# A change to a kernel

A Trainium2 kernel in Tile. Each change is traced through the code before it is run; then its result is given, and at the end why.

## The inputs

From the reference program:

~~~python
D_MODEL = 2048
BATCH = 1
SEQ = 512
DEPTH = 2
N_MIXERS = 2
NORM_EPS = 1e-6
ATT_HEADS = 16
ATT_HEAD_DIM = 128
ATT_WIDTH = ATT_HEADS * ATT_HEAD_DIM
IDX_HEADS = 16
IDX_HEAD_DIM = 64
TOPK_MAX = 256
Q_BLOCK = 128
A_IN = 4 * ATT_WIDTH + IDX_HEADS * IDX_HEAD_DIM + IDX_HEAD_DIM + IDX_HEADS
REL_BUCKETS = 32
REL_MAX_DIST = 128
SSM_EXPAND = 2
SSM_INNER = SSM_EXPAND * D_MODEL
SSM_HEAD_DIM = 64
SSM_HEADS = SSM_INNER // SSM_HEAD_DIM
SSM_GROUPS = 8
SSM_STATE = 128
SSM_CONV = 4
SSM_CHUNK = 128
SSM_CONV_CH = SSM_INNER + 2 * SSM_GROUPS * SSM_STATE
B_IN = SSM_INNER + SSM_CONV_CH + SSM_HEADS
N_A_LAYERS = (DEPTH + N_MIXERS - 1) // N_MIXERS
N_B_LAYERS = DEPTH // N_MIXERS
kernel_name = "hybrid_dsa_ssd_interleaved"
_drawn_inputs = setup_inputs
def setup_inputs(seed: int = 0) -> dict:
    key = jax.random.key(seed)
    ks = jax.random.split(key, 16)
    f32 = jnp.float32
    x = jax.random.normal(ks[0], (BATCH, SEQ, D_MODEL), f32)
    norm_w = 1.0 + 0.02 * jax.random.normal(ks[1], (DEPTH, D_MODEL), f32)
    a_w_in = jax.random.normal(ks[2], (N_A_LAYERS, D_MODEL, A_IN), f32) * D_MODEL ** -0.5
    a_w_out = jax.random.normal(ks[3], (N_A_LAYERS, ATT_WIDTH, D_MODEL), f32) * ATT_WIDTH ** -0.5
    rel_bias = 0.5 * jax.random.normal(ks[4], (REL_BUCKETS, ATT_HEADS), f32)
    b_w_in = jax.random.normal(ks[5], (N_B_LAYERS, D_MODEL, B_IN), f32) * D_MODEL ** -0.5
    b_conv_w = jax.random.normal(ks[6], (N_B_LAYERS, SSM_CONV, SSM_CONV_CH), f32) * SSM_CONV ** -0.5
    b_conv_b = 0.01 * jax.random.normal(ks[7], (N_B_LAYERS, SSM_CONV_CH), f32)
    dt0 = jnp.exp(jax.random.uniform(ks[8], (N_B_LAYERS, SSM_HEADS), f32,
                                     math.log(1e-3), math.log(1e-1)))
    b_dt_bias = dt0 + jnp.log(-jnp.expm1(-dt0))
    b_a_log = jnp.log(jax.random.uniform(ks[9], (N_B_LAYERS, SSM_HEADS), f32, 1.0, 16.0))
    b_d = 1.0 + 0.1 * jax.random.normal(ks[10], (N_B_LAYERS, SSM_HEADS), f32)
    b_norm_w = 1.0 + 0.02 * jax.random.normal(ks[11], (N_B_LAYERS, SSM_INNER), f32)
    b_w_out = jax.random.normal(ks[12], (N_B_LAYERS, SSM_INNER, D_MODEL), f32) * SSM_INNER ** -0.5
    final_norm_w = 1.0 + 0.02 * jax.random.normal(ks[13], (D_MODEL,), f32)
    return {"x": x, "norm_w": norm_w, "a_w_in": a_w_in, "a_w_out": a_w_out, "rel_bias": rel_bias,
            "b_w_in": b_w_in, "b_conv_w": b_conv_w, "b_conv_b": b_conv_b, "b_dt_bias": b_dt_bias,
            "b_a_log": b_a_log, "b_d": b_d, "b_norm_w": b_norm_w, "b_w_out": b_w_out,
            "final_norm_w": final_norm_w}
def setup_inputs(seed=0):
    import zlib
    import numpy as np
    out = dict(_drawn_inputs(seed))
    spreads = {}
    factors = {'b_conv_b': 5.589, 'b_norm_w': 4.043, 'final_norm_w': 2.774}
    for name, (base, spread) in spreads.items():
        noise = np.random.default_rng([zlib.crc32(name.encode()), seed]).standard_normal(out[name].shape)
        drawn = base * np.exp(spread * noise) if base else spread * noise
        out[name] = __import__('jax').numpy.asarray(drawn.astype(out[name].dtype))
    for name, factor in factors.items():
        out[name] = (out[name] * factor).astype(out[name].dtype)
    return out
~~~

## The kernel

This version passes the check below. Parts that the changes do not touch are left out, as marked.

~~~python
import math
from contextlib import ExitStack
import numpy as np
import concourse.bass as bass
import concourse.tile as tile
from concourse import mybir
from concourse._compat import with_exitstack
F32 = mybir.dt.float32
F32R = mybir.dt.float32r
AF = mybir.ActivationFunctionType
ALU = mybir.AluOpType
AX = mybir.AxisListType.X
P = 128
S = 512
D = 2048
KD = D // P
NB = S // P
HA = 16
HI = 64
TOPK = 128
EPS = 1e-6
INNER = 4096
KI = INNER // P
HB = 64
G = 8
STATE = 128
LEAD = 3
HOP = 2
WARM = 14
NEG = -1e30
FILL = -1e37
GONE = -3e38
C_NW0, C_NW1, C_FW, C_BNW, C_CW, C_CB, C_D = 0, 16, 32, 48, 80, 272, 320
NCOLS = 352
@with_exitstack
def kernel_body(
    ctx: ExitStack,
    tc: tile.TileContext,
    xT: bass.AP,
    wa: bass.AP,
    wav: bass.AP,
    wai: bass.AP,
    wao: bass.AP,
    wb: bass.AP,
    wbd: bass.AP,
    wbo: bass.AP,
    cols_in: bass.AP,
    heads_in: bass.AP,
    rel_in: bass.AP,
    onehot_in: bass.AP,
    outT: bass.AP,
):
    nc = tc.nc
    ve, sc, te, gp, sy = nc.vector, nc.scalar, nc.tensor, nc.gpsimd, nc.sync
    const = ctx.enter_context(tc.tile_pool(name="const", bufs=1))
    raw_pool = ctx.enter_context(tc.tile_pool(name="raw", bufs=3))
    slots = ctx.enter_context(tc.tile_pool(name="slots", bufs=86))
    small = ctx.enter_context(tc.tile_pool(name="small", bufs=24))
    banks = ctx.enter_context(tc.tile_pool(name="banks", bufs=8, space=bass.MemoryType.PSUM))
    dram = ctx.enter_context(tc.tile_pool(name="dram", bufs=1, space=bass.MemoryType.DRAM))
    ctx.enter_context(tc.manual_schedule())
    def T(name, dt=F32):
        return slots.tile([P, S], dt, tag="u", name=name)
    def SM(name, n=4):
        return small.tile([P, 4], F32, tag="sm", name=name)[:, :n]
    def PS(name):
        return banks.tile([P, S], F32, tag="s", name=name)
    def f(ap):
        return ap.bitcast(F32)
    def mul(out, a, b):
        ve.tensor_tensor(out=out, in0=a, in1=b, op=ALU.mult)
    def add(out, a, b):
        ve.tensor_tensor(out=out, in0=a, in1=b, op=ALU.add)
    def sub(out, a, b):
        ve.tensor_tensor(out=out, in0=a, in1=b, op=ALU.subtract)
    def split(hi, lo, src):
        sc.copy(out=hi, in_=src)
        yield HOP
        sub(lo, src, f(hi))
    def split_scaled(name, src, col):
        hi, lo = T(name + "h", F32R), T(name + "l", F32R)
        sc.activation(out=hi, in_=src, func=AF.Copy, scale=col)
        yield HOP
        ve.scalar_tensor_tensor(out=lo, in0=src, scalar=col, in1=f(hi), op0=ALU.mult, op1=ALU.subtract)
        return hi, lo
    ones = const.tile([P, P], F32, name="ones")
    ve.memset(ones, 1.0)
    warm = PS("warm")
    for _ in range(WARM):
        te.matmul(warm[:, :P], ones, ones, start=True, stop=True)
    def keep_warm(n):
        w = PS("warm")
        for _ in range(n):
            te.matmul(w[:, :P], ones, ones, start=True, stop=True)
    cols = const.tile([P, NCOLS], F32, name="cols")
    heads = const.tile([HB, 2], F32, name="heads")
    nw0 = const.tile([P, KD], F32, name="nw0")
    sy.dma_start(out=nw0, in_=cols_in[:, C_NW0:C_NW1])
    def cols_load():
        sy.dma_start(out=cols, in_=cols_in)
        ve.tensor_scalar(out=cols[:, C_CW:C_D], in0=cols[:, C_CW:C_D], scalar1=0.5, scalar2=None, op0=ALU.mult)
    def col(base, k):
        if base == C_NW0:
            return nw0[:, k : k + 1]
        return cols[:, base + k : base + k + 1]
    ident = const.tile([P, P], F32, name="ident")
    tri = const.tile([P, P], F32, name="tri")
    cmax = const.tile([P, P], F32, name="cmax")
    m0 = const.tile([P, P], F32, name="m0")
    ve.memset(cmax, 3e38)
    ve.memset(m0, 0.0)
    gp.affine_select(out=ident, in_=ones, pattern=[[1, P]], compare_op=ALU.is_equal, fill=0.0,
                     base=0, channel_multiplier=-1)
    gp.affine_select(out=tri, in_=ones, pattern=[[1, P]], compare_op=ALU.is_ge, fill=0.0,
                     base=0, channel_multiplier=-1)
    gp.affine_select(out=cmax, in_=cmax, pattern=[[-1, P]], compare_op=ALU.is_ge, fill=FILL,
                     base=0, channel_multiplier=1)
    gp.affine_select(out=m0, in_=m0, pattern=[[-1, P]], compare_op=ALU.is_ge, fill=NEG,
                     base=0, channel_multiplier=1)
    rbc = const.tile([P, S], F32, name="rbc")
    rcol = const.tile([P, 4], F32, name="rcol")
    sc.copy(out=rcol, in_=ones[:, :4])
    qscale = const.tile([P, 4], F32, name="qscale")
    iwc = const.tile([P, NB, HA], F32, name="iwc")
    dt_tok = const.tile([P, NB, HB], F32, name="dt_tok")
    aloc = const.tile([P, NB, HB], F32, name="aloc")
    dtd = const.tile([P, 2, HB], F32, name="dtd")
    negA = const.tile([HB, 1], F32, name="negA")
    threads = []
    now = [0]
    def spawn(gen, delay=1):
        threads.append([now[0] + delay, gen])
    def run(gen):
        if gen is not None:
            spawn(gen, 0)
            step_threads()
    def step_threads():
        for th in list(threads):
            while th[0] <= now[0]:
                try:
                    th[0] = now[0] + max(next(th[1]) or 1, 1)
                except StopIteration:
                    threads.remove(th)
                    break
    class Dense:
        def __init__(self, src, ncol, nk, operand, evac, t0=0, t1=S, packed=False, early=None,
                     order=None, keep=(), given=None):
            self.order = list(order or range(nk // 4))
            self.keep, self.given = keep, given
            self.src, self.ncol, self.nk, self.operand, self.evac = src, ncol, nk, operand, evac
            self.t0, self.t1, self.packed, self.early = t0, t1, packed, early
            self.raw = {}
            self.w = {}
        def load(self, c, eng=sy):
            r = raw_pool.tile([P, 16 * P], F32, tag="raw", name="raw")
            src = self.src if self.nk == 16 else self.src[c]
            eng.dma_start(out=r[:, : 16 * self.ncol], in_=src.rearrange("p k j -> p (k j)"))
            n = 4 * self.ncol
            for u in range(4):
                self.raw[4 * c + u] = r[:, u * n : (u + 1) * n]
        def load_unit(self, u, eng):
            r = T("rawu")
            eng.dma_start(out=r, in_=self.src[:, 4 * u : 4 * u + 4].rearrange("p k j -> p (k j)"))
            self.raw[u] = r
        def split_hi(self, u):
            n = 4 * self.ncol
            if self.given and u in self.given.keep:
                return
            if self.packed:
                w = T("wp", F32R).rearrange("p (k j) -> p k j", k=4)
                self.w[u] = [w[:, :, : self.ncol], w[:, :, self.ncol : 2 * self.ncol], w[:, :, : 2 * self.ncol]]
            else:
                self.w[u] = [T(nm, F32R)[:, :n].rearrange("p (k j) -> p k j", k=4) for nm in ("wh", "wl")]
            sc.copy(out=self.w[u][0], in_=self.raw[u].rearrange("p (k j) -> p k j", k=4))
        def split_lo(self, u):
            if self.given and u in self.given.keep:
                return
            hi, lo = self.w[u][:2]
            sub(lo, self.raw.pop(u).rearrange("p (k j) -> p k j", k=4), f(hi))
        def mm(self, u, kk):
            first = u == self.order[0] and kk == 0
            if first:
                self.acc = PS("acc")
            ts, m = slice(self.t0, self.t1), self.ncol
            out = self.acc[:, : self.t1 - self.t0]
            held = self.given.w if self.given and u in self.given.keep else self.w
            w = [a[:, kk] for a in held[u]]
            k = 4 * u + kk
            xh, xl = self.operand(k)
            last = u == self.order[-1] and kk == 3
            if self.packed:
                te.matmul(out[: 2 * m], w[2], xh[:, ts], start=first, stop=last, skip_group_check=True)
                te.matmul(out[:m], w[0], xl[:, ts], start=False, stop=last, skip_group_check=True)
            else:
                te.matmul(out[:m], w[0], xh[:, ts], start=first, stop=False)
                te.matmul(out[:m], w[0], xl[:, ts], start=False, stop=False)
                te.matmul(out[:m], w[1], xh[:, ts], start=False, stop=last)
            if kk == 3 and u not in self.keep:
                del held[u]
            if last:
                run(self.evac(out if self.packed else out[:m]))
    class TokenMajor:
        given, early = None, None
        def __init__(self, src, operand, evac):
            self.src, self.operand, self.evac, self.nk = src, operand, evac, 64
            self.raw, self.w = {}, {}
        def load(self, c, eng=sy):
            r = raw_pool.tile([P, 16 * P], F32, tag="raw", name="raw")
            eng.dma_start(out=r, in_=self.src[c].rearrange("p k j -> p (k j)"))
            for u in range(4):
                self.raw[4 * c + u] = r[:, u * S : (u + 1) * S]
        def split_hi(self, u):
            self.w[u] = [T("wh", F32R), T("wl", F32R)]
            sc.copy(out=self.w[u][0], in_=self.raw[u])
        def split_lo(self, u):
            sub(self.w[u][1], self.raw.pop(u), f(self.w[u][0]))
        def mm(self, u, b):
            if u == 0 and b == 0:
                self.acc = [PS("acc") for _ in range(NB)]
            wh, wl = self.w[u]
            xh, xl = self.operand(u)
            bs, out = slice(b * P, (b + 1) * P), self.acc[b]
            te.matmul(out, xh[:, bs], wh, start=u == 0, stop=False)
            te.matmul(out, xh[:, bs], wl, start=False, stop=False)
            te.matmul(out, xl[:, bs], wh, start=False, stop=u == 15)
            if b == NB - 1:
                del self.w[u]
            if u == 15:
                run(self.evac(out, b))
    tiles = []
    units = []
    hooks = {}
    def dense(src, ncol, nk, operand, evac, **kw):
        d = Dense(src, ncol, nk, operand, evac, **kw)
        tiles.append(d)
        if d.early is None:
            for u in d.order:
                units.append((d, u))
        return d
    def at_unit(idx, fn):
        hooks.setdefault(idx, []).append(fn)
    def rms_chain(acc, count, want_cols, done):
        ss = PS("ss")
        for b in range(NB):
            te.matmul(ss[:, b : b + 1], acc[:, b * P : (b + 1) * P], ones[:, 0:1], start=True, stop=True)
        r = yield from rsqrt_cols(ss[:, :4], count)
        yield 4
        bc = PS("bc")
        for b in range(NB):
            te.matmul(bc[:, b * P : (b + 1) * P], r[:, b : b + 1].to_broadcast([P, P]), ident,
                      start=True, stop=True)
        ve.tensor_copy(out=rbc, in_=bc)
        if want_cols:
# ... lines 254 to 256 left out
    def rsqrt_cols(ss, count):
        n = ss.shape[1]
        v, r, t = SM("v", n), SM("r", n), SM("t", n)
        ve.tensor_scalar(out=v, in0=ss, scalar1=1.0 / count, scalar2=EPS, op0=ALU.mult, op1=ALU.add)
        sc.activation(out=t, in_=v, func=AF.Sqrt)
        yield HOP
        ve.reciprocal(out=r, in_=t)
        mul(t, r, r)
        ve.scalar_tensor_tensor(out=t, in0=t, scalar=-0.5, in1=v, op0=ALU.mult, op1=ALU.mult)
        ve.scalar_tensor_tensor(out=r, in0=t, scalar=1.5, in1=r, op0=ALU.add, op1=ALU.mult)
        return r
    class SquareSum:
        def __init__(self):
            self.acc = None
        def push(self, x):
            q = T("sq")
            sc.activation(out=q, in_=x, func=AF.Square)
            yield HOP
            if self.acc is None:
                self.acc = q
            else:
                add(self.acc, self.acc, q)
    xf, xhl = {}, {}
    def load_x(k, eng):
        xf[k] = T("x")
        eng.dma_start(out=xf[k], in_=xT[k])
    def prep_x(k):
        xhl[k] = yield from split_scaled("x", xf[k], col(C_NW0, k))
    opA = lambda k: xhl[k]
    sum0 = SquareSum()
    def square_x():
        for k in range(KD):
            yield from sum0.push(xf.pop(k))
            yield 1
        yield 4
        yield from rms_chain(sum0.acc, D, True, after_rms0)
    def after_rms0():
        ve.tensor_scalar(out=qscale, in0=rcol, scalar1=P ** -0.5, scalar2=None, op0=ALU.mult)
    bias_scr = dram.tile([HA, P * 385], F32, name="bias_scr")
    def bias_setup():
        rel, oh = T("rel"), T("oh")
        sy.dma_start(out=rel[:32, :HA], in_=rel_in)
        sy.dma_start(out=oh[:32, :384], in_=onehot_in)
        yield 16
        r = PS("r")
        te.matmul(r[:HA, :384], rel[:32, :HA], oh[:32, :384], start=True, stop=True)
        rs, c0 = T("rs"), SM("c0", 1)
        ve.tensor_copy(out=c0[:HA], in_=r[:HA, 0:1])
        ve.tensor_scalar(out=rs[:HA, :384], in0=r[:HA, :384], scalar1=c0[:HA], scalar2=None, op0=ALU.subtract)
        dst = bias_scr.rearrange("h (p m) -> h p m", m=385)[:, :, 0:384]
        sy.dma_start(out=dst, in_=rs[:HA, None, :384].to_broadcast([HA, P, 384]))
    def bias_load(h):
        b = T("bias")
        src = bias_scr[h : h + 1, 127 : 127 + P * 384]
        src = src.rearrange("o (p m) -> (o p) m", m=384)[:, 0:256]
        sy.dma_start(out=b[:, :256], in_=src)
        return b[:, :256]
    iqhl = {}
    ikhl = []
    score = {}
    sel = {}
    def evac_iq(t):
        def go(ps):
            a, b = T("iqa", F32R), T("iqb", F32R)
            for q, h, l in ((a, slice(0, HI), slice(HI, P)), (b, slice(HI, P), slice(0, HI))):
                sc.copy(out=q[h, :384], in_=ps[h])
                yield HOP
                sub(q[l, :384], ps[h], f(q[h, :384]))
            iqhl[t] = (a, b)
        return go
    def evac_idx(ps):
        ik, iw = T("ik"), T("iw")
        mul(ik[:HI], ps[:HI], rbc[:HI])
        mul(iw[HI : HI + HA], ps[HI : HI + HA], rbc[HI : HI + HA])
        hi, la, lb = T("ikh", F32R), T("ikla", F32R), T("iklb", F32R)
        ve.memset(f(la[HI:]), 0.0)
        ve.memset(f(lb[:HI]), 0.0)
        yield 1
        yield from split(hi[:HI], la[:HI], ik[:HI])
        sy.dma_start(out=f(hi[HI:]), in_=f(hi[:HI]))
        sy.dma_start(out=f(lb[HI:]), in_=f(la[:HI]))
        ikhl.extend([hi, la, lb])
        spawn(index_thread(iw), 14)
    def index_thread(iw):
        pt = PS("iwt")
        for b in range(NB):
            te.transpose(pt[:, b * HA : (b + 1) * HA], iw[HI : HI + HA, b * P : (b + 1) * P],
                         ident[HI : HI + HA, HI : HI + HA])
        ve.tensor_tensor(out=iwc, in0=pt[:, : NB * HA].rearrange("p (b h) -> p b h", h=HA),
                         in1=rcol[:, :, None].to_broadcast([P, NB, HA]), op=ALU.mult)
        ve.tensor_scalar(out=iwc, in0=iwc, scalar1=(HA * HI) ** -0.5, scalar2=None, op0=ALU.mult)
        yield 1
        hi, *los = ikhl
        for i in range(1, NB):
            w = (i + 1) * P
            s = T("score")
            score[i] = s
            for h in range(HA):
                q = iqhl[h // 2][h % 2]
                qs = slice((i - 1) * P, i * P)
                ps = PS("dots")
                te.matmul(ps[:, :w], q[:, qs], hi[:, :w], start=True, stop=False)
                te.matmul(ps[:, :w], q[:, qs], los[h % 2][:, :w], start=False, stop=True)
                rl = T("relu")
                yield 1
                sc.activation(out=rl[:, :w], in_=ps[:, :w], func=AF.Relu)
                yield HOP
                if h == 0:
                    ve.tensor_scalar(out=s[:, :w], in0=rl[:, :w], scalar1=iwc[:, i, h : h + 1], scalar2=None,
                                     op0=ALU.mult)
                else:
                    ve.scalar_tensor_tensor(out=s[:, :w], in0=rl[:, :w], scalar=iwc[:, i, h : h + 1],
                                            in1=s[:, :w], op0=ALU.mult, op1=ALU.add)
            dg = s[:, i * P : w]
            ve.tensor_tensor(out=dg, in0=dg, in1=cmax, op=ALU.min)
            spawn(topk_thread(i, w))
        iqhl.clear()
        ikhl.clear()
    def topk_thread(i, w):
        s = score.pop(i)
        for r in range(TOPK // 8):
            m8 = small.tile([P, 8], F32, tag="m8", name="m8")
            ve.max(out=m8, in_=s[:, :w])
            ve.match_replace(out=s[:, :w], in_to_replace=m8, in_values=s[:, :w], imm_value=GONE)
            yield i + 1
        ve.tensor_scalar(out=s[:, :w], in0=s[:, :w], scalar1=-2e38, scalar2=NEG, op0=ALU.is_gt, op1=ALU.mult)
        sel[i] = s
    silu_g, o_wait, og, oghl = {}, {}, {}, {}
    qhl, khl, vhl, bias_t = {}, {}, {}, {}
    def silu_from(ps, out):
        zr, t = T("zr"), T("th")
        ve.scalar_tensor_tensor(out=zr, in0=ps, scalar=0.5, in1=rbc, op0=ALU.mult, op1=ALU.mult)
        yield 1
        sc.activation(out=t, in_=zr, func=AF.Tanh)
        yield HOP
        ve.scalar_tensor_tensor(out=out, in0=t, scalar=1.0, in1=zr, op0=ALU.add, op1=ALU.mult)
    def evac_g(h):
        def go(ps):
            s = T("silug")
            yield from silu_from(ps, s)
            if h in o_wait:
                o = o_wait.pop(h)
                mul(o, o, s)
                og[h] = o
            else:
                silu_g[h] = s
        return go
    def evac_q(h):
        def go(ps):
            hi, lo = T("qh", F32R), T("ql", F32R)
            bias_t[h] = bias_load(h)
            yield from split(hi, lo, ps)
            qhl[h] = (hi, lo)
        return go
    def evac_k(h):
        def go(ps):
            kf, hi, lo = T("kf"), T("kh", F32R), T("kl", F32R)
            mul(kf, ps, rbc)
            yield 1
            yield from split(hi, lo, kf)
            khl[h] = (hi, lo)
            spawn(head_thread(h), 3)
        return go
    def evac_v(grp):
        def go(ps, b):
            hi, lo = T("vh", F32R), T("vl", F32R)
            vhl[grp, b] = (hi, lo)
            sc.activation(out=hi, in_=ps, func=AF.Copy, scale=rcol[:, b : b + 1])
            yield HOP
            ve.scalar_tensor_tensor(out=lo, in0=ps, scalar=rcol[:, b : b + 1], in1=f(hi), op0=ALU.mult,
                                    op1=ALU.subtract)
        return go
# ... lines 429 to 498 left out
    def og_convert_thread():
        for h in range(HA):
            while h not in og:
                yield 1
            x = og.pop(h)
            hi, lo = T("ogh", F32R), T("ogl", F32R)
            yield from split(hi, lo, x)
            oghl[h] = (hi, lo)
        sel.clear()
    x1_scr = dram.tile([KD, P, S], F32, name="x1_scr")
    xres, x1hl = {}, {}
    sum1 = SquareSum()
    def res_load(src, j):
        xres[j] = T("xres")
        sy.dma_start(out=xres[j], in_=src[j])
    def evac_oa(j):
        def go(ps):
            x1 = xres.pop(j)
            add(x1, x1, ps)
            sy.dma_start(out=x1_scr[j], in_=x1)
            if j + 2 < KD:
                res_load(xT, j + 2)
            if j < KD - 1:
                yield 1
            x1hl[j] = yield from split_scaled("x1", x1, col(C_NW1, j))
            yield from sum1.push(x1)
            if j == KD - 1:
                oghl.clear()
                spawn(rms_chain(sum1.acc, D, False, None), 8)
        return go
    r_scr = dram.tile([HB, 768], F32, name="r_scr")
    dt_ready = [False]
    def evac_dt(ps):
        H = slice(0, HB)
        v, v2 = T("dtv")[H], T("dtl")[H]
        sc.copy(out=v2, in_=ps[HB:])
# ... lines 535 to 538 left out
        ve.tensor_scalar(out=v, in0=v, scalar1=heads[:, 0:1], scalar2=None, op0=ALU.add)
        a, u, z, w, pz = T("a")[H], T("uu")[H], T("z")[H], T("w")[H], T("pz")[H]
        yield 1
        sc.activation(out=a, in_=v, func=AF.Abs)
        yield 1
        sc.activation(out=u, in_=a, func=AF.Exp, scale=-1.0)
        yield HOP
        ve.tensor_scalar(out=z, in0=u, scalar1=2.0, scalar2=None, op0=ALU.add)
# ... lines 547 to 553 left out
        ve.tensor_scalar(out=pz, in0=w, scalar1=1.0 / 15, scalar2=1.0 / 13, op0=ALU.mult, op1=ALU.add)
# ... lines 555 to 559 left out
        ve.tensor_scalar(out=v, in0=v, scalar1=0.0, scalar2=None, op0=ALU.max)
        yield 3
        dt = T("dt")[H]
        ve.scalar_tensor_tensor(out=dt, in0=pz, scalar=2.0, in1=v, op0=ALU.mult, op1=ALU.add)
        sc.activation(out=negA, in_=heads[:, 1:2], func=AF.Exp)
        yield HOP
        ve.tensor_scalar(out=negA, in0=negA, scalar1=-1.0, scalar2=None, op0=ALU.mult)
        ad, one = a, u
        ve.tensor_scalar(out=ad, in0=dt, scalar1=negA, scalar2=None, op0=ALU.mult)
# ... lines 569 to 579 left out
        for o, src in ((0, r0[:, : 2 * P]), (256, r2[:, : 2 * P]), (512, r1[:, :P]), (640, r3[:, :P])):
# ... lines 581 to 587 left out
        ve.tensor_copy(out=dt_tok, in_=pt[:, :256].rearrange("p (c h) -> p c h", h=HB))
        ve.tensor_copy(out=aloc, in_=pt[:, 256:].rearrange("p (c h) -> p c h", h=HB))
# ... lines 590 to 594 left out
        ve.tensor_tensor(out=dtd, in0=end[:, : 2 * HB].rearrange("p (c h) -> p c h", h=HB), in1=aloc[:, :2],
                         op=ALU.subtract)
        yield 1
        sc.activation(out=dtd, in_=dtd, func=AF.Exp)
        yield HOP
        ve.tensor_tensor(out=dtd, in0=dtd, in1=dt_tok[:, :2], op=ALU.mult)
# ... lines 601 to 608 left out
        sc.activation(out=hh, in_=rw, func=AF.Identity, scale=col(C_CW, 4 * ct + 3), bias=col(C_CB, ct))
# ... lines 610 to 615 left out
        sc.activation(out=t, in_=hh, func=AF.Tanh)
        yield HOP
        ve.scalar_tensor_tensor(out=out, in0=t, scalar=1.0, in1=hh, op0=ALU.add, op1=ALU.mult)
    def evac_bc(g, which):
        def go(ps):
            v = T("bcv")
            yield from conv_silu(ps, (KI if which is bhl else KI + G) + g, v)
            hi, lo = T("bch", F32R), T("bcl", F32R)
            yield 1
            yield from split(hi, lo, v)
            which[g] = (hi, lo, v)
            if which is chl:
                spawn(cb_thread(g), 11)
        return go
    def cb_thread(g):
        bh, bl, bv = bhl.pop(g)
        ch, cl, _ = chl.pop(g)
# ... lines 633 to 645 left out
        cut = lambda a: a.rearrange("p (e l) -> p e l", l=P)
        tri2 = tri[:, None, :].to_broadcast([P, 2, P])
        ve.tensor_tensor(out=cut(cba)[:, 0:4:2], in0=cut(pa)[:, 0:4:2], in1=tri2, op=ALU.mult)
        sc.copy(out=cut(cba)[:, 1:4:2], in_=cut(pa)[:, 1:4:2])
        yield 1
        ve.tensor_tensor(out=cut(cbb)[:, :2], in0=cut(pb)[:, :2], in1=tri2, op=ALU.mult)
        bth, btl = T("bth", F32R)[:, :256], T("btl", F32R)[:, :256]
        yield from split(bth, btl, pb[:, 256:])
        cbt[g] = [cba[:, :256], cba[:, 256:], cbb[:, :256]]
        state_in[g] = (bth, btl, ch, cl)
    def evac_x(p):
        def go(ps):
            v = T("xs")
            yield from conv_silu(ps, p, v)
            xs[p] = v
        return go
    def evac_z(p):
        def go(ps):
            v = T("zs")
            yield from silu_from(ps, v)
            zs[p] = v
            yield from try_yg(p)
        return go
    yg_scr = dram.tile([KI, P, S], F32, name="yg_scr")
    sum2 = SquareSum()
    SPILL = 24
    def try_yg(p):
        if p in zs and p in yy:
            y = yy.pop(p)
            mul(y, y, zs.pop(p))
            if p < SPILL:
                sy.dma_start(out=yg_scr[p], in_=y)
                yg[p] = None
            else:
                yg[p] = y
            yield 1
            yield from sum2.push(y)
    def bc_load(p):
        ts = []
        for m in range(3):
            t = T("bc")
            src = r_scr[2 * p : 2 * p + 2, 256 * m : 256 * (m + 1)]
            sy.dma_start(out=t.rearrange("p (e l) -> p e l", e=2), in_=src[None].to_broadcast([P, 2, 256]))
            ts.append(t)
        bcl[p] = ts
    heads2 = lambda a: a.rearrange("p (c e d) -> p c e d", e=2, d=64)
    def xdt_make(p, d2):
        ps = PS("xst")
        for c in range(NB):
            te.transpose(ps[:, c * P : (c + 1) * P], xs[p][:, c * P : (c + 1) * P], ident)
        v = T("xdt")
        hs = slice(2 * p, 2 * p + 2)
        yield 2
        ve.tensor_tensor(out=heads2(v), in0=heads2(ps), in1=dt_tok[:, :, hs, None].to_broadcast([P, NB, 2, 64]),
                         op=ALU.mult)
        ve.tensor_tensor(out=heads2(d2), in0=heads2(ps[:, :256]),
                         in1=dtd[:, :, hs, None].to_broadcast([P, 2, 2, 64]), op=ALU.mult)
        yield 1
        st = [T("xdhl", F32R) for _ in range(2)]
        parts = [a.rearrange("p (c x d) -> p c x d", x=4, d=64) for a in st]
        highs, lows = (slice(0, 4, 3), slice(0, 2)), (slice(1, 3), slice(2, 4))
        for c in range(2):
            sc.copy(out=parts[c][:, :, highs[c]], in_=heads2(v)[:, c:4:2])
        yield HOP
        for c in range(2):
            sub(parts[c][:, :, lows[c]], heads2(v)[:, c:4:2], f(parts[c][:, :, highs[c]]))
        xdt[p] = st
    def pairs_thread(p):
        bth, btl, ch, cl = state_in[p // 4]
        d2 = T("xd2")
        for e in range(2):
            yield from xdt_make(p + e, d2[:, 256 * e : 256 * e + 256])
        hi, lo = T("xd2h", F32R), T("xd2l", F32R)
        yield from split(hi, lo, d2)
        yield 8
        st = PS("st")[:, :256]
        blk = lambda a, s: a.rearrange("p (e c d) -> p c e d", e=2, c=2)[:, s]
        for s in range(2):
            ss = slice(s * P, (s + 1) * P)
            te.matmul(st, bth[:, ss], blk(hi, s), start=s == 0, stop=False)
            te.matmul(st, bth[:, ss], blk(lo, s), start=False, stop=False)
            te.matmul(st, btl[:, ss], blk(hi, s), start=False, stop=s == 1)
        sh, sl = T("sth", F32R)[:, :256], T("stl", F32R)[:, :256]
        yield 2
        yield from split(sh, sl, st)
        yield 5
        yo = PS("yo")
        for e in range(2):
            o, es = yo[:, 256 * e : 256 * e + 256], slice(e * P, (e + 1) * P)
            te.matmul(o, sh[:, es], ch[:, 256:], start=True, stop=False)
            te.matmul(o, sh[:, es], cl[:, 256:], start=False, stop=False)
            te.matmul(o, sl[:, es], ch[:, 256:], start=False, stop=True)
        t = T("yo")
        yield 2
        sc.copy(out=t, in_=yo)
        for e in range(2):
            yoff[p + e] = t[:, 256 * e : 256 * e + 256]
    BLOCK = (0, 2, None)
    def m_make(p, m):
# ... lines 745 to 747 left out
        if m == 1:
            ex = T("ex")[:, :256]
            for e in range(2):
                r = slice(64 * e, 64 * e + 64)
                sc.activation(out=ex[r], in_=t3[r, e], func=AF.Exp)
            decay[p] = ex
            yield 1
        for e in range(2):
            parts = ((0, 256, BLOCK[m]),) if m < 2 else ((0, P, 1), (P, 256, 3))
            for a, b, s in parts:
                sc.activation(out=t3[:, e, a:b], in_=t3[:, e, a:b], func=AF.Relu, scale=-1.0,
                              bias=aloc[:, s, 2 * p + e : 2 * p + e + 1])
            yield 1
        sc.activation(out=t, in_=t, func=AF.Exp, scale=-1.0)
        yield HOP
        ve.tensor_tensor(out=t3, in0=t3, in1=cb[:, None, :].to_broadcast([P, 2, 256]), op=ALU.mult)
        hi, lo = T("mh", F32R), T("ml", F32R)
        yield 1
        yield from split(hi, lo, t)
        yield 8
        while m_next[0] != (p, m):
            yield 1
        yield from m_mul(p, m, hi, lo)
    m_tiles = {}
    m_next = [(0, 0)]
    def m_mul(p, m, hi, lo):
        m_next[0] = (p, m + 1) if m < 2 else (p + 1, 0)
        m_tiles.setdefault(p, []).append((hi, lo))
        if m == 2:
            tiles_m = m_tiles.pop(p)
            ys, yc = [PS("y0"), PS("y1")], PS("yc")
            stat = lambda s, n: xdt[p][s % 2][:, 256 * (s // 2) + P * n : 256 * (s // 2) + P * (n + 1)]
            two = lambda a: a.rearrange("p (e l) -> p e l", e=2)
            for s, (hi, lo) in zip((0, 2), tiles_m):
                for e in range(2):
                    x = stat(s, e)
                    out = ys[e][:, 128 * s : 128 * s + 256]
                    te.matmul(out, x, hi[:, 256 * e : 256 * e + 256], start=s == 0, stop=False, skip_group_check=True)
                    te.matmul(out, x, lo[:, 256 * e : 256 * e + 256], start=False, stop=True, skip_group_check=True)
            hi, lo = tiles_m[2]
            for i, s in enumerate((1, 3)):
                ls, out = slice(i * P, (i + 1) * P), two(yc[:, 256 * i : 256 * i + 256])
                te.matmul(out, stat(s, 0), two(hi)[:, :, ls], start=i == 0, stop=False, skip_group_check=True)
                te.matmul(out, stat(s, 0), two(lo)[:, :, ls], start=False, stop=False, skip_group_check=True)
                te.matmul(out, stat(s, 1), two(hi)[:, :, ls], start=False, stop=i == 1, skip_group_check=True)
            v = T("yy")
            while p not in yoff:
                yield 1
            x = xs.pop(p)
            late = slice(256, 512)
            t = yoff.pop(p)
            mul(t, t, decay.pop(p))
            yield 2
            odd = lambda a: a.rearrange("p (c h l) -> p c h l", h=2, l=P)
            for e in range(2):
                r, q = slice(64 * e, 64 * e + 64), slice(64 - 64 * e, 128 - 64 * e)
                ve.scalar_tensor_tensor(out=v[r], in0=x[r], scalar=col(C_D, p)[r], in1=ys[e][r],
                                        op0=ALU.mult, op1=ALU.add)
                yield 1
                add(v[r], v[r], ys[e][q])
                yield 1
                add(odd(v[r])[:, :, 1], odd(v[r])[:, :, 1], odd(yc[r])[:, :, e])
            add(v[:, late], v[:, late], t)
            yield 1
            yy[p] = v
            xdt.pop(p)
            bcl.pop(p)
            yield from try_yg(p)
    PACE = 11
    def ssd_thread():
        while not dt_ready[0]:
            yield 1
        bc_load(0)
        due = 0
        for p in range(KI):
            if p % 2 == 0 and p not in started:
                while p + 1 not in xs or p // 4 not in state_in:
                    yield 1
                started.add(p)
                spawn(pairs_thread(p), 0)
            if p + 1 < KI:
                bc_load(p + 1)
            while p not in xdt:
                yield 1
            for m in range(3):
# ... lines 833 to 836 left out
                if p % 2 == 1 and m == 0 and p + 2 in xs and p + 1 < KI and (p + 1) // 4 in state_in:
                    started.add(p + 1)
                    spawn(pairs_thread(p + 1), 0)
            if p % 4 == 3 and p // 4 > 0:
                cbt.pop(p // 4 - 1)
                state_in.pop(p // 4 - 1)
    started = set()
    opO = lambda k: yghl[k]
    ygr = {}
    def yg_reload(p):
        if yg[p] is None:
            ygr[p] = T("ygr")
            sy.dma_start(out=ygr[p], in_=yg_scr[p])
        else:
            ygr[p] = yg[p]
    def yg_convert(p):
        yghl[p] = yield from split_scaled("yg", ygr.pop(p), col(C_BNW, p))
    x2 = {}
    sum3 = SquareSum()
    def residual_ob(t, ps, j, ts):
        mul(t, ps, rbc[:, ts])
        add(t, t, xres[j][:, ts])
    def evac_ob(j):
        def go(ps):
            t = PS("x2p") if j >= KD - 5 else T("x2")
            residual_ob(t, ps, j, slice(0, S))
            del xres[j]
            if j + 2 < KD:
                res_load(x1_scr, j + 2)
            yield 1
            yield from sum3.push(t)
            sc.activation(out=t, in_=t, func=AF.Copy, scale=col(C_FW, j))
            x2[j] = t
        return go
    def evac_last(half):
        def go(ps):
            j = KD - 1
            ts = slice(256 * half, 256 * half + 256)
            if half == 0:
                x2[j] = T("x2")
            t = x2[j][:, ts]
            residual_ob(t, ps, j, ts)
            q = T("sq")[:, :256]
            sc.activation(out=q, in_=t, func=AF.Square)
            sc.activation(out=t, in_=t, func=AF.Copy, scale=col(C_FW, j))
            yield HOP if half else 6
            ss = PS("ss")
            for sq, base in ((sum3.acc, ts.start), (q, 0)):
                if half and sq is q:
                    keep_warm(4)
                for b in range(2):
                    te.matmul(ss[:, b : b + 1], sq[:, base + b * P : base + (b + 1) * P], ones[:, 0:1],
                              start=sq is sum3.acc and b == 0, stop=sq is q, skip_group_check=True)
            if half:
                keep_warm(4)
            r = yield from rsqrt_cols(ss[:, :2], D)
            yield 1 if half else 6
            bc = PS("bc")
            for b in range(2):
                te.matmul(bc[:, b * P : (b + 1) * P], r[:, b : b + 1].to_broadcast([P, P]), ident,
                          start=True, stop=True)
            rf = T("rf")[:, :256]
            if not half:
                sc.copy(out=rf, in_=bc[:, :256])
                yield 1
            for j in range(0, KD, 2):
                o = T("out")
                for e in range(2):
                    mul(o[:, 256 * e : 256 * e + 256], x2[j + e][:, ts],
                        bc[:, :256] if half and j + e < KD - 5 else rf)
                if half and j == 0:
                    sc.copy(out=rf, in_=bc[:, :256])
                sy.dma_start(out=outT[j : j + 2, :, ts].rearrange("j p l -> p j l"),
                             in_=o.rearrange("p (j l) -> p j l", j=2))
                yield 1 if half else 2
        return go
    def mark():
        return len(units)
    EARLY_TILES = 5
    for t in range(8):
        dense(wa[t], P, 16, opA, evac_iq(t), t0=P, early=t if t < EARLY_TILES else None)
        if t == EARLY_TILES - 1:
            for u in range(4):
                for d in tiles:
                    units.append((d, u))
    dense(wai, 80, 16, opA, evac_idx)
    for h in range(12):
        dense(wa[8 + h], P, 16, opA, evac_g(h))
    for h in range(HA):
        if h % 4 == 0:
            d = TokenMajor(wav[h // 4], opA, evac_v(h // 4))
            tiles.append(d)
            for u in range(16):
                units.append((d, u))
        dense(wa[24 + 2 * h], P, 16, opA, evac_q(h))
        dense(wa[25 + 2 * h], P, 16, opA, evac_k(h))
    u_fill_a = mark()
    for h in range(12, HA):
        dense(wa[8 + h], P, 16, opA, evac_g(h))
    u_out_a = mark()
    for j in range(KD):
        dense(wao[j], P, 16, lambda k: oghl[k], evac_oa(j))
    u_b = mark()
    dense(wbd, HB, 16, opB, evac_dt, packed=True)
    zi = 0
    for g in range(G):
        dense(wb[KI + KI + g], P, 16, opB, evac_bc(g, bhl))
        dense(wb[KI + KI + G + g], P, 16, opB, evac_bc(g, chl))
        for q in range(4):
            dense(wb[KI + 4 * g + q], P, 16, opB, evac_x(4 * g + q))
        for _ in range(3):
            dense(wb[zi], P, 16, opB, evac_z(zi))
            zi += 1
    u_fill_b = mark()
    while zi < KI:
        dense(wb[zi], P, 16, opB, evac_z(zi))
        zi += 1
    u_out_b = mark()
    for j in range(KD - 1):
        dense(wbo[j], P, 32, opO, evac_ob(j))
    first_half = dense(wbo[KD - 1], P, 32, opO, evac_last(0), t1=256, keep=(4, 5, 6, 7))
    dense(wbo[KD - 1], P, 32, opO, evac_last(1), t0=256, order=range(7, -1, -1), given=first_half)
    u_end = mark()
    at_unit(40, lambda: spawn(bias_setup(), 0))
    at_unit(17, lambda: spawn(square_x(), 0))
    at_unit(u_fill_a, lambda: spawn(og_convert_thread(), 0))
    at_unit(u_out_a - 2, lambda: [res_load(xT, j) for j in range(2)])
    at_unit(u_b - 4, lambda: sy.dma_start(out=heads, in_=heads_in))
    at_unit(u_b, lambda: spawn(ssd_thread(), 1))
    EARLY = 18
    def convert_thread():
# ... lines 968 to 971 left out
        for p in range(KI):
            while p >= EARLY and now[0] < 4 * (u_out_b - 3):
                yield 1
            while p not in yg:
                yield 1
            while nxt < KI and nxt in yg and nxt <= p + 3:
# ... lines 978 to 989 left out
    def load_next(eng=sy):
        if nxt_chunk[0] < len(chunks):
            d, c = chunks[nxt_chunk[0]]
            d.load(c, eng)
            nxt_chunk[0] += 1
    early = tiles[:EARLY_TILES]
    def load_early(u, eng):
        if u:
            early[0].load_unit(u, eng)
        for k in range(4 * u, 4 * u + 4):
            load_x(k, eng)
            if k == 0:
                early[0].load_unit(u, eng)
            yield 1
        for d in early[1:]:
            d.load_unit(u, eng)
            yield 1
    def load_early_thread():
        for u in range(1, 4):
            yield from load_early(u, sc)
            yield 3
        load_next(sc)
        yield 8
        load_next(sc)
        yield 16
        load_next(sc)
    for _ in load_early(0, sy):
        pass
    def prep_x_thread():
        for k in range(4, KD):
            spawn(prep_x(k), 0)
            yield 3
    def split_now(i):
        d, u = units[i]
        d.split_hi(u)
        d.split_lo(u)
# ... lines 1026 to 1029 left out
    for _ in x0:
# ... lines 1031 to 1033 left out
        for _ in prep_x(k):
# ... lines 1035 to 1059 left out
def _rel_onehot():
    n = np.maximum(255 - np.arange(384), 0)
    nf = np.maximum(n, 1).astype(np.float32)
    large = 16 + (np.log(nf / np.float32(16)) / np.float32(math.log(8.0)) * np.float32(16)).astype(np.int32)
    bucket = np.where(n < 16, n, np.minimum(large, 31))
    return (bucket[None, :] == np.arange(32)[:, None]).astype(np.float32)
def _tiled(w):
    k, n = w.shape
    return np.ascontiguousarray(w.reshape(k // P, P, n // P, P).transpose(2, 1, 0, 3))
def _cols(v):
    return np.ascontiguousarray(v.reshape(-1, P).T)
def kernel(**inputs):
# ... lines 1072 to 1089 left out
        "wa": _tiled(main),
# ... lines 1091 to 1105 left out
    args = [nc.dram_tensor(n, x.shape, _mybir.dt.from_np(x.dtype), kind="ExternalInput").ap()
            for n, x in arrays.items()]
    args.append(nc.dram_tensor("out_0_dram", (KD, P, S), F32, kind="ExternalOutput").ap())
# ... lines 1109 to 1114 left out
~~~

## The check

Each version is built for the chip and then run in the instruction-level simulator with its race detector on. The run must end, and the outputs must be finite and agree with the reference within bounds. A version can fail by a data race, a semaphore race, a deadlock, NaN or inf, wrong values, a read of memory that it has not written, or a refusal by the build. The simulator fills memory that was never written with NaN and refuses most reads of bytes that still belong to an earlier tile. Tile gives a tile its slot at its first write; tiles of one tag take their slots in the order in which the code first writes them, while other ready work may be reordered; a deadlock over slots is found when the kernel is built.

## Change 1, to the kernel above

~~~diff
--- before.py
+++ after.py
@@ -703,12 +703,12 @@
         yield 1
         st = [T("xdhl", F32R) for _ in range(2)]
         parts = [a.rearrange("p (c x d) -> p c x d", x=4, d=64) for a in st]
-        highs, lows = (slice(0, 4, 3), slice(0, 2)), (slice(1, 3), slice(2, 4))
+        highs, lows = slice(0, 4, 3), slice(1, 3)
         for c in range(2):
-            sc.copy(out=parts[c][:, :, highs[c]], in_=heads2(v)[:, c:4:2])
+            sc.copy(out=parts[c][:, :, highs], in_=heads2(v)[:, c:4:2])
         yield HOP
         for c in range(2):
-            sub(parts[c][:, :, lows[c]], heads2(v)[:, c:4:2], f(parts[c][:, :, highs[c]]))
+            sub(parts[c][:, :, lows], heads2(v)[:, c:4:2], f(parts[c][:, :, highs]))
         xdt[p] = st
     def pairs_thread(p):
         bth, btl, ch, cl = state_in[p // 4]
@@ -761,9 +761,19 @@
         sc.activation(out=t, in_=t, func=AF.Exp, scale=-1.0)
         yield HOP
         ve.tensor_tensor(out=t3, in0=t3, in1=cb[:, None, :].to_broadcast([P, 2, 256]), op=ALU.mult)
-        hi, lo = T("mh", F32R), T("ml", F32R)
         yield 1
-        yield from split(hi, lo, t)
+        if m < 2:
+            hi, lo = T("mh", F32R), T("ml", F32R)
+            yield from split(hi, lo, t)
+        else:
+            hi, lo = T("m0", F32R), T("m1", F32R)
+            cut = lambda a: a.rearrange("p (c x l) -> p c x l", c=2, x=2)
+            src = t.rearrange("p (e c l) -> p e c l", e=2, c=2)
+            for e, a in enumerate((hi, lo)):
+                sc.copy(out=cut(a)[:, :, 0], in_=src[:, e])
+            yield HOP
+            for e, a in enumerate((hi, lo)):
+                sub(cut(a)[:, :, 1], src[:, e], f(cut(a)[:, :, 0]))
         yield 8
         while m_next[0] != (p, m):
             yield 1
@@ -775,21 +785,19 @@
         m_tiles.setdefault(p, []).append((hi, lo))
         if m == 2:
             tiles_m = m_tiles.pop(p)
-            ys, yc = [PS("y0"), PS("y1")], PS("yc")
+            ys = [PS("y0"), PS("y1")]
             stat = lambda s, n: xdt[p][s % 2][:, 256 * (s // 2) + P * n : 256 * (s // 2) + P * (n + 1)]
-            two = lambda a: a.rearrange("p (e l) -> p e l", e=2)
             for s, (hi, lo) in zip((0, 2), tiles_m):
                 for e in range(2):
                     x = stat(s, e)
                     out = ys[e][:, 128 * s : 128 * s + 256]
                     te.matmul(out, x, hi[:, 256 * e : 256 * e + 256], start=s == 0, stop=False, skip_group_check=True)
                     te.matmul(out, x, lo[:, 256 * e : 256 * e + 256], start=False, stop=True, skip_group_check=True)
-            hi, lo = tiles_m[2]
             for i, s in enumerate((1, 3)):
-                ls, out = slice(i * P, (i + 1) * P), two(yc[:, 256 * i : 256 * i + 256])
-                te.matmul(out, stat(s, 0), two(hi)[:, :, ls], start=i == 0, stop=False, skip_group_check=True)
-                te.matmul(out, stat(s, 0), two(lo)[:, :, ls], start=False, stop=False, skip_group_check=True)
-                te.matmul(out, stat(s, 1), two(hi)[:, :, ls], start=False, stop=i == 1, skip_group_check=True)
+                for e in range(2):
+                    out = ys[e][:, None, 128 * s : 128 * s + 128].to_broadcast([P, 2, P])
+                    te.matmul(out, stat(s, e), tiles_m[2][e][:, 256 * i : 256 * i + 256].rearrange("p (x l) -> p x l", x=2),
+                              start=False, stop=True, skip_group_check=True)
             v = T("yy")
             while p not in yoff:
                 yield 1
@@ -798,7 +806,6 @@
             t = yoff.pop(p)
             mul(t, t, decay.pop(p))
             yield 2
-            odd = lambda a: a.rearrange("p (c h l) -> p c h l", h=2, l=P)
             for e in range(2):
                 r, q = slice(64 * e, 64 * e + 64), slice(64 - 64 * e, 128 - 64 * e)
                 ve.scalar_tensor_tensor(out=v[r], in0=x[r], scalar=col(C_D, p)[r], in1=ys[e][r],
@@ -806,7 +813,6 @@
                 yield 1
                 add(v[r], v[r], ys[e][q])
                 yield 1
-                add(odd(v[r])[:, :, 1], odd(v[r])[:, :, 1], odd(yc[r])[:, :, e])
             add(v[:, late], v[:, late], t)
             yield 1
             yy[p] = v
~~~

### Trace

1. The hunks, in the diff's order.
   - `xdt_make`: tile 1 of `xdhl` (chunks 1 and 3) changes from [h0 h1 l0 l1] to [h0 l0 l1 h1], the layout tile 0 already has. Tag `u`, count unchanged.
   - `m_make`: for `m == 2` the two F32R tiles are filled per head, high and low interleaved per chunk. Tag `u`, still two tiles.
   - `m_mul`: the bank `yc` goes. The chunk-1 and chunk-3 products go into `ys[e]` through an output view with a repeated dimension. `two` and the unpacking of `tiles_m[2]` go.
   - Combination: `odd` and the add from `yc` go.

2. `xdt_make`. `heads2(v)[:, c:4:2]` is [128, 2, 2, 64]: for c=1, chunks 1 and 3, two heads, 64 columns. `parts[1][:, :, slice(0, 4, 3)]` takes x=0 and x=3, shape [128, 2, 2, 64], so the copy matches. `slice(1, 3)` takes x=1 and x=2 for the lows. All 512 columns of each tile are written: two halves of four blocks of 64. The sub's third operand is the same high slice that the scalar copy wrote, so no unwritten byte is read.

3. Readers of the layout. `stat(s, n)` picks tile `s % 2`, columns 256*(s//2)+128*n.
   - s=1, n=0: tile 1, columns 0..127 = [h0 l0].
   - s=1, n=1: columns 128..255 = [l1 h1].
   - s=3: columns 256..383 and 384..511, the same arrangement for chunk 3.
   Even s uses tile 0, whose layout is untouched. The only printed reader of tile 1 is the rewritten loop. Consistent.

4. `m_make` for `m == 2`. The printed activations fill `t3[:, e, 0:128]` with block 1 and `t3[:, e, 128:256]` with block 3, so `t` is (e, c, l), and `src` with e=2, c=2 has l=128. `src[:, e]` is [128, 2, 128]. `cut(a)` with c=2, x=2 has l=128, and `cut(a)[:, :, 0]` is [128, 2, 128] at columns 0..127 and 256..383; the lows go to 128..255 and 384..511. Both tiles are filled before use. `m0` here is only a tile name; the constant `m0` is not rebound. The lines that define `t` and `cb` are left out, but `yield from split(hi, lo, t)` previously accepted full tiles, which fixes `t` at 512 columns.

5. Slot order. Before, `mh` and `ml` were first written by the scalar copy and, after HOP, the sub. For `m == 2` both tiles are now first written by scalar copies before HOP. Does an extra tile live longer? Two tiles are taken either way, the second a step earlier, and `m_mul` drops both with `tiles_m`. No new data wait is formed: the copies read only `t`, and the matmuls come later in code order. Growth is negligible. On PSUM, one bank per pair is saved from eight.

6. The main product in `m_mul`, bank bits. For each e:
   - s=0: output columns 0..255, `start=True`. The bank's bits clear, then these columns are written; the low matmul adds.
   - s=2: columns 256..511, `start=False`. The bits are clear there, so the first matmul overwrites and the low adds.
   - s=1: columns 128..255, `start=False`, bits set: adds. s=3: columns 384..511, bits set: adds.
   The Trainium skill's PSUM page says a matmul without `first_mm` adds where the bit is set. No start reaches the bank again, so no partial sum is dropped. `stop=True` on earlier matmuls has no effect on the data by the same page, and `skip_group_check=True` is on each.

7. Shapes of the new matmul. Output `ys[e][:, None, 128*s:128*s+128].to_broadcast([P, 2, P])` is [128, 2, 128] with a zero step in dimension 1. The moving operand `tiles_m[2][e][:, 256*i:256*i+256]` viewed as x=2, l=128 is [128, 2, 128], F32R in SBUF. Stationary is 128 by 128, F32R. There are 256 output columns, within one bank; the partition comes from dim 0 alone. Legal by shape.

8. Does naming each PSUM column twice lose an addition? Streamed column 0..127 carries M high, 128..255 M low, both landing on columns 128*s+l. The Trainium skill's page on TensorE has one moving column entering per cycle and results leaving a column at a time, and the PSUM page makes accumulation per output element. By that the second visit finds the bit set and adds. The warning about repeated destinations concerns DMA, which keeps its read and write apart; it is not stated for PE. The skill does not say outright that a repeated column within one matmul adds, so a model that forms one vector sum and stores it would keep only the low part and give wrong values. This stays a residual risk, not a shown fault.

9. Algebra, assuming the add. For e=0, rows 0..63 hold h0·(Mh+Ml), rows 64..127 l0·(Mh+Ml). For e=1, rows 64..127 hold h1, rows 0..63 l1. The combining code reads `ys[e][r]` with r=64e.. and adds `ys[e][q]`, the other half, so high and low sum to x·M. Chunk 1 lands at columns 128..255 and chunk 3 at 384..511, the places `odd(...)[:, :, 1]` used to address. The old `yc` held the same terms except low·low. Nothing is counted twice.

10. Synchronisation and leftovers. The reads of `ys[e]` follow the four new matmuls in code, and Tile tracks accesses by bank, so VectorE waits for the last of them. `yc`, `two` and `odd` have no printed use left. Removing `add(odd...)` leaves `v[r]` complete before `add(v[:, late], v[:, late], t)`. The middle `yield 1` stays and harms nothing. Each vector op has one PSUM input, `ys[e]`.

11. Weighing. Layout, fills, indices, bits and order close. The riskiest access is the zero-step output of the matmul. The line that closes it is `start=False` over columns that the s=0 and s=2 matmuls have already marked written, with element-wise accumulation as columns stream. If that were modelled as one store, wrong values would come first. The forecast is a pass, with that one real doubt.

Verdict before the run: it passes the check (chance of passing: 60 in 100).

### Result

The version was refused by the build.

~~~text
AssertionError: Matmult output 0 (y0_9728): the access pattern [[512, 128], [0, 2], [1, 128]] ([step, count] pairs, steps in elements) names some elements more than once. No semaphore wait can go between two writes of one instruction, and bass does not define which of them stays (an accumulating DMA loses additions). Name each element once, or split the instruction into several, each waiting for the one before to complete.
  line 1060, in kernel_body: step_threads()
  line 141, in step_threads: th[0] = now[0] + max(next(th[1]) or 1, 1)
  line 780, in m_make: yield from m_mul(p, m, hi, lo)
  line 799, in m_mul: te.matmul(out, stat(s, e), tiles_m[2][e][:, 256 * i : 256 * i + 256].rearrange("p (x l) -> p x l", x=2),
~~~

## Trying a fix

The message refuses the output of the new chunk-1/3 matmul: y0 is `ys[0]`, [512, 128] is its partitions, [1, 128] the columns and [0, 2] the repeated dimension. That comes from `ys[e][:, None, 128 * s : 128 * s + 128].to_broadcast([P, 2, P])`, a line of the change. With s=1, moving columns 0..127 (high) and 128..255 (low) both name output columns 128..255; s=3 has the same slip at 384..511. Step 7 called this view legal, and step 8 raised the repeat only as a doubt about values. A repair must name each column once per instruction yet keep both additions. Splitting the moving block into a high and a low matmul does that, retains the new layout and needs no `yc`. No other printed matmul output repeats a column.

~~~diff
--- before.py
+++ after.py
@@ -796,7 +796,8 @@
             for i, s in enumerate((1, 3)):
                 for e in range(2):
-                    out = ys[e][:, None, 128 * s : 128 * s + 128].to_broadcast([P, 2, P])
-                    te.matmul(out, stat(s, e), tiles_m[2][e][:, 256 * i : 256 * i + 256].rearrange("p (x l) -> p x l", x=2),
-                              start=False, stop=True, skip_group_check=True)
+                    out = ys[e][:, 128 * s : 128 * s + 128]
+                    for a in (256 * i, 256 * i + P):
+                        te.matmul(out, stat(s, e), tiles_m[2][e][:, a : a + P],
+                                  start=False, stop=True, skip_group_check=True)
             v = T("yy")
             while p not in yoff:
~~~

Each output is now 128 distinct columns, so the refusal goes. The s=0 and s=2 matmuls have already marked columns 128..255 and 384..511, so both parts add with `start=False`. Eight matmuls per pair replace four, with no new tile or bank. The new risks are an F32R matmul of only 128 moving columns, and a slot deadlock that the refusal hid, since both tiles for `m == 2` are now written before HOP. Neither looks likely. Chance of passing: 88 in 100.

The patched version passed the check.

The pass confirms that one matmul per part, each with 128 distinct output columns, cures the fault for the check; the patched version was not run on a chip. Neither feared risk, the 128-column F32R matmul or a slot deadlock, showed. High and low still add into `ys[e]`, and `yc` stays gone. The patch gives up one matmul for both parts, so eight stand where the change had four. The pass does not show what one instruction with a repeated output column would compute.

## Why change 1 failed

The rule that decides the case comes from the build's message: no semaphore wait fits between two writes of one instruction, so an output must name each element once. Before the change the high and low products went out as separate matmuls, each with distinct columns of `yc`. Accumulation then happened from one matmul to the next, which is what the Trainium skill's PSUM page describes with its written bits. The patched version returns to that form inside `ys[e]`.

On a chip. The build refuses this version, so no program exists and nothing reaches a chip.

The trace in hindsight. Step 8 saw the repeated column but left it as a residual doubt about values. It set the repeated-destination warning aside with "The warning about repeated destinations concerns DMA", and inferred from columns entering one per cycle that "the second visit finds the bit set and adds". It kept only wrong values as a risk and did not ask whether the builder accepts such an output.

Step 7 had already written "a zero step in dimension 1" and "Legal by shape", testing column count, bank and partition but not whether the elements were distinct. The printed code gave a hint: every `.to_broadcast` in the shown lines before the change is a source, as `rcol[:, :, None].to_broadcast([P, NB, HA])` is where `iwc` is filled, and the new one is an output. Step 11 repeated the inference as the closing line. Steps 2, 3, 4 and 6 hold, and the patched version rests on their layout and bits.

To carry over. When a change puts a broadcast, a zero step or overlapping rows on an instruction's output, count the distinct elements against the product of the pattern's counts. If they differ, expect the build to refuse it, for a matmul that accumulates into PSUM as well.
